# A change to a kernel

A Trainium2 kernel in raw Bass. Each change is traced through the code before it is run; then its result is given, and at the end why.

## The inputs

From the reference program:

~~~python
D_MODEL = 1024
BATCH = 1
SEQ = 512
DEPTH = 2
EPS = 1e-6
BLOCK = 128
MLA_HEADS = 8
MLA_Q_LORA = 256
MLA_KV_LORA = 128
MLA_NOPE = 64
MLA_ROPE = 32
MLA_V = 64
ROPE_BASE = 10000.0
DIL_HEADS = 8
DIL_HEAD_DIM = 64
DIL_PATTERNS = ((128, 1), (512, 4), (2048, 16))
SWA_Q_HEADS = 16
SWA_KV_HEADS = 2
SWA_HEAD_DIM = 64
SWA_WINDOW = 128
D_FF = -(-8 * D_MODEL // (3 * 256)) * 256
N_EVEN = (DEPTH + 1) // 2
N_ODD = DEPTH // 2
MIX_IN_A = MLA_Q_LORA + MLA_KV_LORA + MLA_ROPE
MIX_IN_B = 3 * DIL_HEADS * DIL_HEAD_DIM
MIX_IN = MIX_IN_A + MIX_IN_B
MIX_OUT = MLA_HEADS * MLA_V + DIL_HEADS * DIL_HEAD_DIM
MLA_QK = MLA_NOPE + MLA_ROPE
SWA_QKV = (SWA_Q_HEADS + 2 * SWA_KV_HEADS) * SWA_HEAD_DIM
SWA_OUT = SWA_Q_HEADS * SWA_HEAD_DIM
N_A = DEPTH // 2
N_B = DEPTH - N_A
GLA_HEADS = 4
GLA_DK = (D_MODEL // 2) // GLA_HEADS
GLA_DV = D_MODEL // GLA_HEADS
GLA_GATE_RANK = 16
GLA_TAU = 16.0
GLA_CHUNK = 64
GLA_SPLITS = list(np.cumsum(GLA_COLS)[:-1].tolist())
DIFF_HEADS = 8
def setup_inputs(seed=0):
    out = dict(first_inputs(seed))
    for name, value in second_inputs(seed + 1).items():
        if name != "x":
            out[name + "_2"] = value
    return out
def setup_inputs(seed=0):
    import zlib
    import numpy as np
    out = dict(_drawn_inputs(seed))
    spreads = {}
    factors = {'e_q_norm': 5.362,
     'e_kv_norm': 3.152,
     'a_head_norm_2': 5.027,
     'kv_norm_2': 6.968,
     'k_norm_2': 8.0,
     'b_norm_2': 8.0,
     'b_q_norm_2': 8.0,
     'b_head_norm_2': 7.574}
    for name, (base, spread) in spreads.items():
        noise = np.random.default_rng([zlib.crc32(name.encode()), seed]).standard_normal(out[name].shape)
        drawn = base * np.exp(spread * noise) if base else spread * noise
        out[name] = __import__('jax').numpy.asarray(drawn.astype(out[name].dtype))
    for name, factor in factors.items():
        out[name] = (out[name] * factor).astype(out[name].dtype)
    return out
~~~

## The kernel

This version passes the check below. Parts that the changes do not touch are left out, as marked.

~~~python
from contextlib import ExitStack
import numpy as np
import concourse.bass as bass
from concourse import mybir
F32 = mybir.dt.float32
F32R = mybir.dt.float32r
U32 = mybir.dt.uint32
ACT = mybir.ActivationFunctionType
ALU = mybir.AluOpType
P = 128
TOK = 512
TB = TOK // P
# ... lines 13 to 38 left out
        self.base, self.entries, self.count = base, entries, len(entries)
def same(base, array, elems, n, first=0):
# ... lines 41 to 51 left out
        self.sem, self.base = sem, base
# ... lines 53 to 63 left out
def _build(nc, dram, ctx):
# ... lines 65 to 68 left out
        st = make(chunks, *args)
# ... lines 70 to 72 left out
    W = dram
# ... lines 74 to 93 left out
    for layer in range(2):
        if layer == 1:
            st_dv = stage(same, W["w_b_v"], KD * 256, 4)
            st_diff = stage(same, W["w_b_qk"], KD * 256, 8)
# ... lines 98 to 173 left out
    ps = ctx.enter_context(nc.psum_tensor("ps", [P, 8, TOK], F32))
# ... lines 175 to 179 left out
    w_used = sem("w_used")
# ... lines 181 to 188 left out
    def sems(tag, names):
        return {n: sem(f"{tag}_{n}") for n in names.split()}
# ... lines 191 to 205 left out
    def round_weights(act, upto):
        for c in range(prepared["act"], min(upto + 1, len(CHUNKS))):
            elems, slot = CHUNKS[c][1], c % NS
            act.wait_ge(w_loaded[slot], 16 * (c // NS + 1))
            act.activation(wh[slot][:, 0:elems], raw[slot][:, 0:elems], ACT.Copy).then_inc(w_rounded, 1)
            prepared["act"] = c + 1
    def split_weights(dve, upto):
        for c in range(prepared["dve"], min(upto + 1, len(CHUNKS))):
            elems, slot = CHUNKS[c][1], c % NS
            dve.wait_ge(w_rounded, c + 1)
            dve.tensor_tensor(wl[slot][:, 0:elems], raw[slot][:, 0:elems],
                              wh[slot][:, 0:elems].bitcast(F32), ALU.subtract).then_inc(w_split, 1)
            prepared["dve"] = c + 1
# ... lines 219 to 237 left out
    norm_sems = sems("norm", "squared summed totaled logged rstd scaled rounded split")
    resid_sems = sems("resid", "added")
    up_sems = sems("up", "scaled acted made rounded split")
# ... lines 241 to 248 left out
    class Norm:
        def __init__(self, nt, src, outs, root):
            n = nt * len(outs)
            self.s = marks(norm_sems, dict(squared=nt, summed=nt, totaled=0, logged=1, rstd=1, scaled=n,
                                           rounded=n, split=n))
            self.nt, self.src, self.root = nt, src, root
            self.outs, self.bank = outs, T_BANK
    def norm_act(act, N, ready):
# ... lines 257 to 262 left out
        act.activation(N.root, ps[:, N.bank, :], ACT.Ln, bias=eps[:, 0:1],
                       scale=1.0 / (N.nt * P)).then_inc(s["logged"].sem, 1)
        wait_for(act, s["logged"], 1)
        act.activation(N.root, N.root, ACT.Exp, scale=-0.5).then_inc(s["rstd"].sem, 1)
        m = 0
        for hi, _, _ in N.outs:
            for t in range(N.nt):
                m += 1
                wait_for(act, s["scaled"], m)
                act.activation(hi[:, t, :], xf[:, (m - 1) % 2, :], ACT.Copy).then_inc(s["rounded"].sem, 1)
    def norm_dve(dve, N):
        s = N.s
        wait_for(dve, s["rstd"], 1)
        if s["split"].base:
            wait_for(dve, s["split"], 0)
        todo = [(hi, lo, g, t) for hi, lo, g in N.outs for t in range(N.nt)]
        def scale(m):
            _, _, g, t = todo[m]
            if m >= 2:
                wait_for(dve, s["split"], m - 1)
# ... lines 283 to 285 left out
        for m, (hi, lo, g, t) in enumerate(todo):
            if m + 1 < len(todo):
                scale(m + 1)
            wait_for(dve, s["rounded"], m + 1)
            dve.tensor_tensor(lo[:, t, :], xf[:, m % 2, :], hi[:, t, :].bitcast(F32),
                              ALU.subtract).then_inc(s["split"].sem, 1)
# ... lines 292 to 297 left out
    class Fold:
        def __init__(self, after, hi, lo, weight, inner=None, more=False, turn=False):
# ... lines 300 to 302 left out
            self.s = marks(norm_sems, dict(rounded=2 * KD if more else KD, split=2 * KD if more else KD,
                                           squared=k * steps, summed=k * (KD - 1), totaled=k, logged=k,
# ... lines 305 to 313 left out
    def high(act, F, hi, weight, t):
        act.activation(hi[:, t, :], h[:, t, :], ACT.Copy, scale=weight(t)).then_inc(F.s["rounded"].sem, 1)
    def low(dve, F, hi, lo, weight, t):
        dve.scalar_tensor_tensor(out=lo[:, t, :], in0=h[:, t, :], scalar=weight(t),
                                 in1=hi[:, t, :].bitcast(F32), op0=ALU.mult, op1=ALU.subtract)\
           .then_inc(F.s["split"].sem, 1)
# ... lines 320 to 335 left out
    def fold_dve(dve, F, n):
        R, s = F.after, F.s
        for t in range(n * R.nt, (n + 1) * R.nt):
            wait_for(dve, s["rounded"], t + 1)
# ... lines 340 to 366 left out
    def input_low(dve, F, t):
        wait_for(dve, F.s["rounded"], t + 1)
# ... lines 369 to 373 left out
    def input_act(act, F):
# ... lines 375 to 382 left out
        round_weights(act, 1)
    def input_dve(dve, F):
# ... lines 385 to 392 left out
        split_weights(dve, 1)
# ... lines 394 to 399 left out
    def root_act(act, F):
# ... lines 401 to 403 left out
        act.activation(to[:, :], ps[:, F.bank, :], ACT.Ln, bias=eps[:, 0:1], scale=1.0 / D)\
           .then_inc(s["logged"].sem, 1)
        wait_for(act, s["logged"], 1)
        act.activation(to[:, :], to[:, :], ACT.Exp, scale=-0.5).then_inc(s["rstd"].sem, 1)
        if F.inner:
            wait_for(act, s["scaled"], 2)
            act.activation(rstd[:, :], rstd[:, :], ACT.Ln, bias=eps[:, 0:1], scale=1.0 / D)\
               .then_inc(s["logged"].sem, 1)
            wait_for(act, s["logged"], 2)
# ... lines 413 to 432 left out
        def __init__(self, st, kt, nt, xs, ready, before=0, prev=None, flip=0):
# ... lines 434 to 452 left out
    def resid_first(pe, R, k):
        c = R.st.base
        if k == 0:
            pe.wait_ge(w_split, c + 1)
            banks_read(pe, R, 0)
        wait_for(pe, R.ready, max(1, k + 1 - R.before))
        return resid_tile(pe, R, c, k)
    def resid_pe(pe, R, done=0, late=0, between={}):
        def go(n, k):
            between.get((n, k), lambda: None)()
            if n == 0:
                last = resid_first(pe, R, k)
            else:
                if k == 0:
                    pe.wait_ge(w_split, R.st.base + n + 1)
                    banks_read(pe, R, n)
                last = resid_tile(pe, R, R.st.base + n, k)
            if k == R.kt - 1:
                last.then_inc(w_used, 1)
        order = [(0, k) for k in range(done, R.kt)]
        if late:
            cut = R.kt - late
            order = ([(0, k) for k in range(done, cut)] + [(1, k) for k in range(cut)]
                     + [(0, k) for k in range(cut, R.kt)] + [(1, k) for k in range(cut, R.kt)])
        for n, k in order:
            go(n, k)
        for n in range(2 if late else 1, R.st.count):
            for k in range(R.kt):
                go(n, k)
    def resid_act(act, R):
        def one(c, n):
            if R.fold:
                fold_act(act, R.fold, n)
            else:
                act.wait_ge(w_used, c + 1)
            round_weights(act, c + 2)
        each_chunk(R.st, one)
    def resid_dve(dve, R):
        def one(c, n):
            par = R.pair(c)
            dve.wait_ge(w_used, c + 1)
# ... lines 494 to 497 left out
            split_weights(dve, c + 2)
        each_chunk(R.st, one)
    class Up:
        def __init__(self, st, fold, swiglu, prev, root, flip):
# ... lines 502 to 504 left out
            self.s = marks(up_sems, dict(scaled=2 * st.count, acted=n, made=n if swiglu else 0, rounded=n, split=n))
# ... lines 506 to 510 left out
    def up_pe(pe, U):
        def one(c, n):
# ... lines 513 to 516 left out
            for k in range(KD):
                if n == 0:
                    wait_for(pe, U.fold.s["split"], k + 1)
# ... lines 520 to 522 left out
            last.then_inc(w_used, 1)
# ... lines 524 to 526 left out
    def up_act(act, U):
        s = U.s
        def one(c, n):
# ... lines 530 to 532 left out
            if U.swiglu:
                wait_for(act, s["scaled"], 2 * n + 1)
                act.activation(sq[:, par, :], sq[:, par, :], ACT.Silu).then_inc(s["acted"].sem, 1)
                round_weights(act, c + 2)
                wait_for(act, s["made"], n + 1)
                act.activation(at_tile(hidh, n), sq[:, 2 + par, :], ACT.Copy).then_inc(s["rounded"].sem, 1)
            else:
                for j in range(2):
                    wait_for(act, s["scaled"], 2 * n + j + 1)
                    wait_past(act, s["split"], 2 * n + j - 1)
                    act.activation(sq[:, 2 + j, :], sq[:, j, :], ACT.Square).then_inc(s["acted"].sem, 1)
                for j in range(2):
                    wait_for(act, s["acted"], 2 * n + j + 1)
                    act.activation(at_tile(hidh, 2 * n + j), sq[:, 2 + j, :], ACT.Copy).then_inc(s["rounded"].sem, 1)
                round_weights(act, c + 2)
        each_chunk(U.st, one)
    def up_dve(dve, U):
        s = U.s
        def one(c, n):
            par = U.pair(c)
            dve.wait_ge(w_used, c + 1)
            if n == 0 and U.root:
                wait_for(dve, *U.fold.root)
            if U.swiglu:
# ... lines 557 to 562 left out
                wait_past(dve, s["split"], n - 1)
                dve.tensor_tensor(sq[:, 2 + par, :], sq[:, par, :], xf[:, par, :],
                                  ALU.mult).then_inc(s["made"].sem, 1)
                split_weights(dve, c + 2)
                wait_for(dve, s["rounded"], n + 1)
                dve.tensor_tensor(at_tile(hidl, n), sq[:, 2 + par, :], at_tile(hidh, n).bitcast(F32),
                                  ALU.subtract).then_inc(s["split"].sem, 1)
            else:
# ... lines 571 to 575 left out
                for j in range(2):
                    wait_for(dve, s["rounded"], 2 * n + j + 1)
                    dve.tensor_tensor(at_tile(hidl, 2 * n + j), sq[:, 2 + j, :],
                                      at_tile(hidh, 2 * n + j).bitcast(F32), ALU.subtract).then_inc(s["split"].sem, 1)
                split_weights(dve, c + 2)
# ... lines 581 to 584 left out
    def latents_pe(pe):
        for n in range(2):
# ... lines 587 to 592 left out
            for k in range(KD):
                if n == 0:
                    wait_for(pe, f_attn0.s["split"], k + 1)
# ... lines 596 to 600 left out
            last.then_inc(w_used, 1)
            if n == 0:
                root_pe(pe, f_attn0)
    def dil_values_pe(pe, n, middle=lambda: None):
# ... lines 605 to 616 left out
        last.then_inc(w_used, 1)
    def dil_values_act(act, n):
        act.wait_ge(w_used, st_dilv.base + n + 1)
# ... lines 620 to 627 left out
    def latents_act(act):
        root_act(act, f_attn0)
        round_weights(act, st_dilv.base + 1)
# ... lines 631 to 634 left out
    def latents_dve(dve):
        wait_for(dve, *f_attn0.root)
        dve.wait_ge(w_used, st_ein.base + 1)
# ... lines 638 to 641 left out
        split_weights(dve, st_dilv.base)
        dve.wait_ge(w_used, st_ein.base + 2)
# ... lines 644 to 653 left out
        split_weights(dve, st_dilv.base + 1)
    rope_loaded = sem("rope_loaded")
    key_placed = sem("key_placed")
    att_sems = sems("att", "q_made q_staged k_staged v_staged scored masked exped inverted normed turned pt_copied "
                    "pv_done o_rounded o_taken es tab_loaded0 tab_loaded1")
    def att_counts(kind, pairs):
        two = 2 * pairs if kind == "mla" else pairs
        more = kind in ("dil", "swa")
        return dict(q_made=pairs if kind == "dil" else 0, q_staged=two, k_staged=0 if kind == "swa" else two,
# ... lines 663 to 671 left out
        A.kind, A.st, A.pairs, A.scale, A.first_out = kind, st, pairs, scale, first_out
# ... lines 673 to 706 left out
    def att_pe(pe, A, ready, R=None):
        s, kind = A.s, A.kind
        after = [lambda k=k: resid_first(pe, R, k) for k in range(KD - 1)] if R else []
        for sm, v in ready:
            wait_for(pe, sm, v)
        def tile(bank, w_h, w_l, col, x, ks, n=KD):
# ... lines 713 to 716 left out
        def pieces(p, st):
            if kind == "swa":
                c = A.st.base + p
                w_h, w_l = chunk_w(c, KD, P)
                def quarter(n):
# ... lines 722 to 725 left out
                    if n == 3:
                        last.then_inc(w_used, 1)
                return [lambda n=n: quarter(n) for n in range(4)]
            if kind == "dil":
                c = A.st.base + p
                def half(which, n):
# ... lines 732 to 737 left out
                    if n == 1:
                        last.then_inc(w_used if which else s["q_made"].sem, 1)
                return [lambda a=a, n=n: half(a, n) for a in range(2) for n in range(2)]
            c = A.st.base + 2 * p
            def queries():
# ... lines 743 to 750 left out
                last.then_inc(w_used, 1)
# ... lines 752 to 758 left out
            def values():
# ... lines 760 to 766 left out
                last.then_inc(w_used, 1)
# ... lines 768 to 793 left out
        def turn_p(p, hh, blocks):
            if kind == "swa":
                return turn_band(p, hh, blocks[0] // 2)
            for i in blocks:
                a, b = span(A, i)
                u = 8 * p + 4 * hh + i
                wait_for(pe, s["normed"], u + 1)
                wait_past(pe, s["pt_copied"], u - 1)
                for j in range((b - a) // P):
                    last = pe.transpose(ps[:, T_BANK + i % 2, j * P:(j + 1) * P],
                                        probs(A, hh, i)[:, j * P:(j + 1) * P], ident[:, :])
                last.then_inc(s["turned"].sem, 1)
# ... lines 806 to 826 left out
        def step(p, st, nx, prev):
# ... lines 828 to 843 left out
            turn_p(p, 0, (0, 1))
            some()
            turn_p(p, 0, (2, 3))
# ... lines 847 to 849 left out
            turn_p(p, 1, (0, 1))
            some()
            turn_p(p, 1, (2, 3))
# ... lines 853 to 861 left out
    def att_act(act, A, ready=()):
# ... lines 863 to 875 left out
        def values(p, st):
            act.wait_ge(w_used, A.st.base + 2 * p + 2)
            act.activation(A.v[st][:, :, :], ps[:, A0, :].rearrange("p (a b) -> p a b", a=TB),
                           ACT.Copy).then_inc(s["v_staged"].sem, 1)
        def project(p, st):
            if kind in ("dil", "swa"):
                load_table(p, st)
            if kind == "mla":
                keys(p, st)
                values(p, st)
                round_weights(act, A.st.base + 3)
# ... lines 887 to 924 left out
        def step(p, st, nx, prev):
# ... lines 926 to 930 left out
            if kind != "mla":
                round_weights(act, A.st.base + p + 2)
# ... lines 933 to 936 left out
            if nx and kind == "mla":
                values(nx[0], nx[1])
                round_weights(act, A.st.base + 2 * nx[0] + 3)
            copy_pt(p, 1)
        attention_steps(A.pairs, project, step, tail)
    def att_dve(dve, A, ready=()):
# ... lines 943 to 949 left out
        def rotate(p, st):
            dve.wait_ge(w_used, A.st.base + 2 * p + 1)
# ... lines 952 to 954 left out
        def keys(p, st):
            dve.wait_ge(w_used, A.st.base + p + 1)
            dve.tensor_tensor(A.k[st][:, :], ps[:, A1, :], rstd[:, :], ALU.mult).then_inc(s["k_staged"].sem, 1)
        def queries(p, st):
            if kind == "swa":
                dve.wait_ge(w_used, A.st.base + p + 1)
            else:
                wait_for(dve, s["q_made"], p + 1)
            dve.tensor_tensor(A.q[st][:, :], ps[:, A0, :], rstd[:, :], ALU.mult).then_inc(s["q_staged"].sem, 1)
        def project(p, st):
            if kind == "swa":
                neg_sinks(p, st)
                split_weights(dve, A.st.base + 1)
                queries(p, st)
            elif kind == "mla":
                rotate(p, st)
                split_weights(dve, A.st.base + 3)
# ... lines 972 to 1019 left out
        def step(p, st, nx, prev):
# ... lines 1021 to 1027 left out
            if kind != "mla":
                split_weights(dve, A.st.base + p + 2)
# ... lines 1030 to 1032 left out
            if nx and kind == "mla":
                split_weights(dve, A.st.base + 2 * nx[0] + 3)
# ... lines 1035 to 1050 left out
    def swa_kv_pe(pe):
# ... lines 1052 to 1054 left out
        for k in range(KD):
            wait_for(pe, f_attn1.s["split"], k + 1)
# ... lines 1057 to 1065 left out
        last.then_inc(w_used, 1)
    def swa_kv_act(act):
        root_act(act, f_attn1)
        act.wait_ge(w_used, st_okv.base + 1)
# ... lines 1070 to 1073 left out
        round_weights(act, st_swa.base + 1)
# ... lines 1075 to 1081 left out
    G = sems("gla", "tables z_taken pre_made biased absed exped1 logged combined scanned q_made "
             "q_taken k_taken v0_made v_taken g_taken cum_taken diff e ks qs products merged zeroed "
             "eb qe dlast elast kt_made kt_turned ktt_taken upd_made state out_made squared summed "
             "gated hlogged hrstd hy hy2 rounded split")
# ... lines 1086 to 1091 left out
    def gla_pieces(pe, hd):
        c = st_gla.base + 4 * hd
        def half(which, n):
# ... lines 1095 to 1103 left out
            if n == 1:
                last.then_inc(w_used if which else G["q_made"], 1)
        def value(t):
# ... lines 1107 to 1118 left out
            elif t == 3:
                last.then_inc(w_used, 1)
        def gate(j, n):
# ... lines 1122 to 1128 left out
            if n == 1:
                last.then_inc(w_used, 1)
# ... lines 1131 to 1133 left out
    def gla_gate_pe(pe):
# ... lines 1135 to 1137 left out
        for k in range(KD):
            wait_for(pe, f_a.s["split"], k + 1)
            last = mm3(pe, ps[:, 3, :], w_h[:, k, :], w_l[:, k, :], xh[:, k, :], xl[:, k, :],
                       k == 0, k == KD - 1)
        last.then_inc(w_used, 1)
# ... lines 1143 to 1153 left out
    def gla_gate_act(act):
# ... lines 1155 to 1159 left out
        round_weights(act, st_gla.base + 1)
# ... lines 1161 to 1170 left out
        act.activation(g_b[:, :, :], g_b[:, :, :], ACT.Ln, bias=1.0).then_inc(G["logged"], 1)
        round_weights(act, st_gla.base + 2)
        gla_values(act, 0, 0)
        round_weights(act, st_gla.base + 3)
        gla_values(act, 0, 1)
        round_weights(act, st_gla.base + 4)
    def gla_gate_dve(dve):
# ... lines 1178 to 1181 left out
        dve.wait_ge(w_used, st_z.base + 1)
# ... lines 1183 to 1185 left out
        split_weights(dve, st_gla.base + 1)
        dve.wait_ge(G["logged"], 1)
# ... lines 1188 to 1194 left out
        split_weights(dve, st_gla.base + 2)
        gla_begin(dve, 0)
        split_weights(dve, st_gla.base + 4)
        gla_gates(dve, 0)
    def gla_query(dve, hd):
        dve.wait_ge(G["q_made"], hd + 1)
# ... lines 1201 to 1204 left out
    def gla_key(dve, hd):
        dve.wait_ge(w_used, st_gla.base + 4 * hd + 1)
# ... lines 1207 to 1209 left out
    def gla_values(act, hd, j):
        if j == 0:
            act.wait_ge(G["v0_made"], hd + 1)
        else:
            act.wait_ge(w_used, st_gla.base + 4 * hd + 2)
# ... lines 1215 to 1220 left out
    def gla_gates(dve, hd):
        for j in range(2):
            dve.wait_ge(w_used, st_gla.base + 4 * hd + 3 + j)
# ... lines 1224 to 1241 left out
    def gla_pe(pe):
# ... lines 1243 to 1293 left out
        def out_tile(k):
            if k == 0:
                pe.wait_ge(G["g_taken"], 8)
            resid_first(pe, r_aout, k)
# ... lines 1298 to 1303 left out
    def gla_act(act):
        def square(hd):
            act.wait_ge(G["out_made"], 4 * hd + 4)
            wait_past(act, G["split"], 2 * hd)
# ... lines 1308 to 1315 left out
        def rounded(hd):
            for dv in range(2):
                act.wait_ge(G["hy2"], 2 * hd + dv + 1)
                act.activation(oh[:, 2 * hd + dv, :], g_y[:, dv, :], ACT.Copy).then_inc(G["rounded"], 1)
        def tail(hd, st):
            square(hd)
            root(hd)
            rounded(hd)
        def step(hd, st, nx, prev):
            for lv, s_ in enumerate(LEVELS):
# ... lines 1326 to 1335 left out
                if prev:
# ... lines 1337 to 1340 left out
                    elif lv == 3:
                        rounded(prev[0])
# ... lines 1343 to 1345 left out
                if lv == 2:
                    round_weights(act, st_gla.base + 4 * hd + 5)
                elif lv == 4:
                    round_weights(act, st_gla.base + 4 * hd + 6)
                elif lv == 6 and nx:
                    round_weights(act, st_gla.base + 4 * hd + 7)
# ... lines 1352 to 1356 left out
            if nx:
                gla_values(act, nx[0], 1)
                round_weights(act, st_gla.base + 4 * hd + 8)
# ... lines 1360 to 1366 left out
    def gla_dve(dve):
# ... lines 1368 to 1388 left out
        def split(hd):
            for dv in range(2):
                dve.wait_ge(G["rounded"], 2 * hd + dv + 1)
                to = oh[:, 2 * hd + dv, :]
                dve.tensor_tensor(ol[:, 2 * hd + dv, :], g_y[:, dv, :], to.bitcast(F32), ALU.subtract)\
                   .then_inc(G["split"], 1)
        def tail(hd, st):
            scale(hd)
            split(hd)
        def step(hd, st, nx, prev):
# ... lines 1399 to 1401 left out
            for lv, s_ in enumerate(LEVELS):
# ... lines 1403 to 1421 left out
                if lv == 3:
                    split_weights(dve, st_gla.base + 4 * hd + 5)
                elif lv == 5:
                    split_weights(dve, st_gla.base + 4 * hd + 6)
                if prev:
                    if lv == 2:
                        scale(prev[0])
                    elif lv == 3:
                        split(prev[0])
# ... lines 1431 to 1441 left out
            if nx:
                gla_begin(dve, nx[0])
                split_weights(dve, st_gla.base + 4 * hd + 7)
# ... lines 1445 to 1454 left out
            if nx:
                split_weights(dve, st_gla.base + 4 * hd + 8)
# ... lines 1457 to 1459 left out
    F = sems("diff", "v_staged v_placed q_made raw_staged squared sums_made logged rooted q_staged k_staged "
             "scored masked exped inverted p_scaled normed turned pt_copied pv_done o_taken")
    H = sems("hn", "squared summed logged rooted scaled rounded split")
    NHD = 8
# ... lines 1464 to 1475 left out
    def lambda_dve(dve):
        root_dve(dve, f_b)
        for t in range(KD):
            wait_for(dve, f_b.s["rounded"], KD + t + 1)
# ... lines 1480 to 1492 left out
    def diff_values_pe(pe):
        for n in range(4):
# ... lines 1495 to 1498 left out
            if n == 1:
                wait_for(pe, f_b.s["logged"], 1)
            last_pair = r_mlp[1].pair(st_dv.base - 1)
            for k in range(KD):
                if n == 0:
                    wait_for(pe, f_b.s["split"], k + 1)
                for t in (1, 3, 2 - 2 * last_pair, 2 * last_pair):
                    if n == 0 and k == 0:
                        wait_for(pe, r_mlp[1].added, KD if t == 2 * last_pair else KD - 1)
                    last = mm3(pe, ps[:, 4 * (n % 2) + t, 0:256], xh[:, k, t * P:(t + 1) * P],
                               xl[:, k, t * P:(t + 1) * P], w_h[:, k, :], w_l[:, k, :],
                               k == 0, k == KD - 1)
                if n == 0 and k == 3:
                    root_pe(pe, f_b)
            last.then_inc(w_used, 1)
    def diff_values_act(act, n):
        act.wait_ge(w_used, st_dv.base + n + 1)
        if n == 0:
            wait_for(act, *f_b.turned)
        for t in range(TB):
            act.activation(f_vo[:, 2 * n:2 * n + 2, t * P:(t + 1) * P],
                           ps[:, 4 * (n % 2) + t, 0:256].rearrange("p (a b) -> p a b", a=2), ACT.Copy,
                           scale=roots[:, t:t + 1]).then_inc(F["v_staged"], 1)
        round_weights(act, st_dv.base + n + 2)
    def diff_pe(pe):
        def half(p, st, which, n):
            c = st_diff.base + p
            w_h, w_l = chunk_w(c, KD, 256)
            if n == 0 and which == 0:
                pe.wait_ge(w_split, c + 1)
                if p == 0:
                    pe.wait_ge(F["v_staged"], 12)
                    wait_for(pe, f_b.s["split"], 2 * KD)
            if n == 0:
                wait_past(pe, F["logged"], 2 * p - 1 + which)
            x = (xh, xl) if which else (f_kh, f_kl)
            for k in range(4 * n, 4 * n + 4):
                last = mm3(pe, ps[:, which, :], w_h[:, k, which * P:(which + 1) * P],
                           w_l[:, k, which * P:(which + 1) * P], x[0][:, k, :], x[1][:, k, :],
                           k == 0, k == KD - 1)
            if n == 1:
                last.then_inc(w_used if which else F["q_made"], 1)
        def sums(p, which):
            pe.wait_ge(F["squared"], 2 * p + which + 1)
            pe.wait_ge(F["raw_staged"], 2 * p + which + 1)
            pe.matmul(ps[:, which, :], blockones[:, :], sq[:, which, :], start=True, stop=True)\
              .then_inc(F["sums_made"], 1)
        def scores(p, st, rows_of):
            if rows_of[0] == 0:
                pe.wait_ge(F["q_staged"], p + 1)
                pe.wait_ge(F["k_staged"], p + 1)
                if p == 0:
                    pe.wait_ge(F["v_staged"], 16)
            for i in rows_of:
                for hh in range(2):
                    n = 2 * i + hh
                    wait_past(pe, F["masked"], 8 * p + n - 2 if n > 4 else 8 * (p - 1) + min(n + 4, 8))
                    rows = slice(64 * hh, 64 * hh + 64)
                    pe.matmul(ps[:, F_BANK[n], 0:(i + 1) * P], FQ[st][rows, i * P:(i + 1) * P],
                              FK[st][rows, 0:(i + 1) * P], start=True, stop=True).then_inc(F["scored"], 1)
        def turn_p(p, st, blocks):
            for i in blocks:
                u = TB * p + i
                pe.wait_ge(F["normed"], u + 1)
                wait_past(pe, F["pt_copied"], u - 1)
                pe.wait_ge(F["masked"], clip(8 * (p + 1) + 2, 8 * NHD))
                for j in range(i + 1):
                    last = pe.transpose(ps[:, T_BANK + i % 2, j * P:(j + 1) * P],
                                        f_probs(st, i)[:, j * P:(j + 1) * P], ident[:, :])
                last.then_inc(F["turned"], 1)
        def pv(p):
            pe.wait_ge(F["pt_copied"], TB * (p + 1))
            wait_past(pe, H["logged"], p)
            pe.wait_ge(F["v_placed"], p + 1)
            for j in range(TB):
                last = pe.matmul(ps[:, O_BANK, j * P:TOK], f_v[:, j * P:(j + 1) * P], f_pt[:, j, j * P:TOK],
                                 start=(j == 0), stop=(j == TB - 1))
            last.then_inc(F["pv_done"], 1)
        def head_sum(p):
            pe.wait_ge(F["o_taken"], p + 1)
            pe.wait_ge(H["squared"], p + 1)
            pe.matmul(ps[:, O_BANK, :], ones[:, :], sq[:, 0, :], start=True, stop=True)\
              .then_inc(H["summed"], 1)
# ... lines 1582 to 1590 stand in the diff
            if prev:
                turn_p(*prev, (0, 1))
            if nx:
# ... lines 1594 to 1607 stand in the diff
                sums(nx[0], 1)
        def before_four(p, st):
# ... lines 1610 to 1616 stand in the diff
                half(p, st, which, 0)
                half(p, st, which, 1)
            sums(p, 0)
            sums(p, 1)
        attention_steps(NHD, project, step, tail)
    def past_two(p):
        return p >= 2
    def clip(v, top):
        return min(v, top)
    def diff_act(act):
        def square(p, which):
            act.wait_ge(F["raw_staged"], 2 * p + which + 1)
            wait_past(act, F["sums_made"], 2 * p - 1 + which)
            if which == 0:
                wait_past(act, H["summed"], p - 2)
            act.activation(sq[:, which, :], f_raw[:, which, :], ACT.Square).then_inc(F["squared"], 1)
        def root(p, which):
            act.wait_ge(F["sums_made"], 2 * p + which + 1)
            wait_past(act, F["k_staged" if which else "q_staged"], p)
            if which == 0:
                wait_past(act, H["scaled"], p - 2)
            act.activation(sq[:, 2 + which, :], ps[:, which, :], ACT.Ln, bias=eps[:, 0:1],
                           scale=1.0 / 64).then_inc(F["logged"], 1)
            act.wait_ge(F["logged"], 2 * p + which + 1)
            act.activation(sq[:, 2 + which, :], sq[:, 2 + which, :], ACT.Exp, scale=-0.5)\
               .then_inc(F["rooted"], 1)
        def exps(p, st, rows_of):
            for i, hh in [(i, hh) for i in rows_of for hh in range(2)]:
                row = 4 * hh + i
                act.wait_ge(F["masked"], 8 * p + 2 * i + hh + 1)
                x = f_probs(2 if hh else st, i)
                act.activation(x, x, ACT.Exp, scale=-1.0, bias=nmax[:, row:row + 1],
                               accum_out=rsum[:, row:row + 1]).then_inc(F["exped"], 1)
        def copy_pt(p, blocks):
            for i in blocks:
                act.wait_ge(F["turned"], TB * p + i + 1)
                wait_past(act, F["pv_done"], p)
                act.activation(f_pt[:, 0:i + 1, i * P:(i + 1) * P],
                               ps[:, T_BANK + i % 2, 0:(i + 1) * P].rearrange("p (a b) -> p a b", a=i + 1),
                               ACT.Copy).then_inc(F["pt_copied"], 1)
        def place_values(p):
            act.wait_ge(F["v_staged"], 4 * (p // 2 + 1))
            wait_past(act, F["pv_done"], p)
            stand_alone(act.activation(f_v[:, :], at_tile(f_vo, p), ACT.Copy)).then_inc(F["v_placed"], 1)
        def output(p):
            act.wait_ge(F["pv_done"], p + 1)
            act.wait_ge(F["v_placed"], p + 1)
            stand_alone(act.activation(at_tile(f_vo, p), ps[:, O_BANK, :], ACT.Copy)).then_inc(F["o_taken"], 1)
        def output_square(p):
            act.wait_ge(F["sums_made"], clip(2 * p + 5, 2 * NHD))
            wait_past(act, H["summed"], p)
            act.activation(sq[:, 0, :], ps[:, O_BANK, :], ACT.Square).then_inc(H["squared"], 1)
        def head_root(p):
            act.wait_ge(H["summed"], p + 1)
            act.wait_ge(F["q_staged"], clip(p + 3, NHD))
            wait_past(act, H["scaled"], p)
            act.activation(sq[:, 2, :], ps[:, O_BANK, :], ACT.Ln, bias=eps[:, 0:1], scale=1.0 / P)\
               .then_inc(H["logged"], 1)
            act.wait_ge(H["logged"], p + 1)
# ... lines 1676 to 1691 stand in the diff
            if prev:
                copy_pt(prev[0], (0, 1))
# ... lines 1694 to 1707 stand in the diff
                root(nx[0], 1)
            if prev:
                output_square(prev[0])
        def tail(p, st):
            copy_pt(p, (0, 1))
            place_values(p)
            copy_pt(p, (2, 3))
            rounded(5)
            head_root(p - 1)
            rounded(6)
            output(p)
            output_square(p)
            head_root(p)
            rounded(7)
        def project(p, st):
            for which in range(2):
                square(p, which)
            for which in range(2):
                root(p, which)
        for n in range(4):
            diff_values_act(act, n)
        attention_steps(NHD, project, step, tail)
    def diff_dve(dve):
        def raw(p, which):
            if which == 0:
                dve.wait_ge(F["q_made"], p + 1)
            else:
                dve.wait_ge(w_used, st_diff.base + p + 1)
            wait_past(dve, F["k_staged" if which else "q_staged"], p)
            wait_past(dve, F["squared"], 2 * p - 1 + which)
            dve.tensor_tensor(f_raw[:, which, :], ps[:, which, :], rstd[:, :], ALU.mult)\
               .then_inc(F["raw_staged"], 1)
        def normed(p, st, which):
            to, g, nm = ((FQ[st], "q", "q_staged"), (FK[st], "k", "k_staged"))[which]
            dve.wait_ge(F["rooted"], 2 * p + which + 1)
            dve.scalar_tensor_tensor(out=to[:, :], in0=f_raw[:, which, :],
                                     scalar=gains[:, GAINS[g]:GAINS[g] + 1],
                                     in1=sq[:, 2 + which, :], op0=ALU.mult, op1=ALU.mult)\
               .then_inc(F[nm], 1)
        def mask(p, st, rows_of):
            wait_past(dve, F["exped"], 8 * p)
            wait_past(dve, F["normed"], TB * p)
            for i, hh in [(i, hh) for i in rows_of for hh in range(2)]:
                n = 2 * i + hh
                row = 4 * hh + i
                dve.wait_ge(F["scored"], 8 * p + n + 1)
                if hh == 0:
                    wait_past(dve, F["turned"], TB * (p - 2) + i + 1)
                stand_alone(dve.tensor_tensor_reduce(
                    f_probs(2 if hh else st, i), ps[:, F_BANK[n], 0:(i + 1) * P],
                    f_causal[:, TOK - (i + 1) * P:TOK], -0.125, 3e38, ALU.add, ALU.min,
                    nmax[:, row:row + 1])).then_inc(F["masked"], 1)
        def norm(p, st):
            dve.wait_ge(F["exped"], 8 * p + 8)
            dve.reciprocal(rinv[:, 0:8], rsum[:, 0:8]).then_inc(F["inverted"], 1)
            dve.wait_ge(F["inverted"], 2 * p + 1)
            dve.tensor_scalar(lamr, rinv[:, 4:8], lam[:, 7:8], None, ALU.mult).then_inc(F["inverted"], 1)
            for i in range(TB):
                dve.tensor_scalar(f_probs(st, i), f_probs(st, i), rinv[:, i:i + 1], None,
                                  ALU.mult).then_inc(F["p_scaled"], 1)
            dve.wait_ge(F["inverted"], 2 * p + 2)
            for i in range(TB):
                dve.wait_ge(F["p_scaled"], TB * p + i + 1)
                dve.scalar_tensor_tensor(out=f_probs(st, i), in0=f_probs(2, i), scalar=lamr[:, i:i + 1],
                                         in1=f_probs(st, i), op0=ALU.mult, op1=ALU.add)\
                   .then_inc(F["normed"], 1)
        def head_scale(p):
            dve.wait_ge(H["rooted"], p + 1)
            dve.wait_ge(H["squared"], p + 1)
            dve.scalar_tensor_tensor(out=at_tile(f_vo, p), in0=at_tile(f_vo, p), scalar=lam[:, 5:6],
                                     in1=sq[:, 2, :], op0=ALU.mult, op1=ALU.mult).then_inc(H["scaled"], 1)
        def split(*tiles):
            for t in tiles:
                dve.wait_ge(H["rounded"], t + 1)
                dve.tensor_tensor(f_kl[:, t, :], f_vo[:, t, :], f_kh[:, t, :].bitcast(F32), ALU.subtract)\
# ... lines 1783 to 1803 stand in the diff
            split(6)
            head_scale(p)
            split(7)
        def project(p, st):
            for which in range(2):
                raw(p, which)
            for which in range(2):
                normed(p, st, which)
        split_weights(dve, st_diff.base + 1)
        attention_steps(NHD, project, step, tail)
    def halves(stages, fold, swiglu, kt):
        flip = stages[0][0].base % 2
        ups, downs = [], []
        for up, down in stages:
            ups.append(Up(up, fold, swiglu, downs[-1] if downs else fold.after, not downs, flip))
            downs.append(Resid(down, kt, 1, (hidh, hidl), ups[-1].s["split"], prev=ups[-1], flip=flip))
        return ups, downs
    f_ffn, f_mlp, u_ffn, r_ffn, u_mlp, r_mlp = [], [], [], [], [], []
    def add_ffn(layer, after):
        f_ffn.append(Fold(after, xh, xl, gain(f"ffn{layer}")))
        ups, downs = halves(st_ffn[2 * layer:2 * layer + 2], f_ffn[-1], True, KF)
        u_ffn.extend(ups)
        r_ffn.extend(downs)
    def add_mlp(layer, after):
        f_mlp.append(Fold(after, xh, xl, gain(f"mlp{layer}")))
        ups, downs = halves(st_mlp[2 * layer:2 * layer + 2], f_mlp[-1], False, KH)
        u_mlp.extend(ups)
        r_mlp.extend(downs)
    f_attn0 = Fold(None, xh, xl, gain("attn0"), turn=True)
    n_cq = Norm(2, lambda t: lraw[:, t, :], [(e_cqh, e_cql, GAINS["e_q"])], e_q1[:, 0, :])
    n_ck = Norm(1, lambda t: lraw[:, 2 + t, :], [(e_ckh, e_ckl, GAINS["e_kv"])], e_q1[:, 0, :])
    r_eout = Resid(st_eout, KD, 2, (oh, ol), a_dil.s["o_taken"], before=4)
    add_ffn(0, r_eout)
    f_attn1 = Fold(r_ffn[1], xh, xl, gain("attn1"), turn=True)
    r_oout = Resid(st_oout, KD, 2, (oh, ol), a_swa.s["o_taken"])
    add_ffn(1, r_oout)
    f_a = Fold(r_ffn[3], xh, xl, lambda t: fin_a[:, t:t + 1], inner=gain("final"), turn=True)
    r_aout = Resid(st_aout, KD, 2, (oh, ol), G["split"])
    add_mlp(0, r_aout)
    f_b = Fold(r_mlp[1], xh, xl, gain("kv"), more=True, turn=True)
    r_bout = Resid(st_bout, KD, 2, (f_kh, f_kl), H["split"])
    add_mlp(1, r_bout)
    CONSTS = 6
    @block.sync
    def _(sp):
        x_t = dram["x_t"].rearrange("p (a b) -> p a b", a=KD)
        def load_x(j):
            sp.dma_start(h[:, 2 * j:2 * j + 2, :], x_t[:, 2 * j:2 * j + 2, :]).then_inc(x_loaded[j], 16)
        def load_w(c):
            array, elems, at = CHUNKS[c]
            wait_past(sp, w_used, c - NS + 1)
            sp.dma_start(raw[c % NS][:, 0:elems], array[at]).then_inc(w_loaded[c % NS], 16)
        sp.dma_start(gains[:, :], dram["gains"]).then_inc(gains_loaded, 16)
        load_x(0)
        sp.dma_start(raw[0][:, 0:HALF], W["w_e_in"][0][:, 0:HALF]).then_inc(w_first, 16)
        load_x(1)
        sp.dma_start(raw[0][:, HALF:SLOT], W["w_e_in"][0][:, HALF:SLOT]).then_inc(w_loaded[0], 16)
        load_x(2)
        load_x(3)
        load_w(1)
        sp.dma_start(ident[:, :], dram["ident"]).then_inc(const_loaded, 16)
        sp.dma_start(kc_tab, dram["rope_k"][0]).then_inc(rope_loaded, 16)
        sp.dma_start(ks_tab, dram["rope_k"][1]).then_inc(rope_loaded, 16)
        load_w(2)
        sp.dma_start(e_causal[:, :], dram["tab_causal"]).then_inc(const_loaded, 16)
        sp.dma_start(e_ropeq[:, :], dram["rope_q"]).then_inc(const_loaded, 16)
        sp.dma_start(blockones[:, :], dram["blockones"]).then_inc(const_loaded, 16)
        for c in range(3, len(CHUNKS)):
            load_w(c)
        out = dram["out_t"].rearrange("p (a b) -> p a b", a=KD)
        for t in range(KD):
            wait_for(sp, r_mlp[3].added, t + 1)
            sp.dma_start(out[:, t, :], h[:, t, :]).then_inc(out_stored, 16)
        sp.wait_ge(out_stored, 16 * KD)
    @block.tensor
    def _(pe):
        pe.wait_ge(consts_made, 2)
        latents_pe(pe)
        dil_values_pe(pe, 0)
        norm_pe(pe, n_cq)
        dil_values_pe(pe, 1, lambda: norm_pe(pe, n_ck))
        pe.wait_ge(const_loaded, 64)
        att_pe(pe, a_mla, [(n_cq.s["split"], 2), (n_ck.s["split"], 1), (key_placed, 4)])
        att_pe(pe, a_dil, [], r_eout)
        resid_pe(pe, r_eout, KD - 1)
        for layer in range(2):
            if layer == 1:
                swa_kv_pe(pe)
                att_pe(pe, a_swa, [(kv_taken, TB + 1)], r_oout)
                resid_pe(pe, r_oout, KD - 1)
            for half in range(2):
                up_pe(pe, u_ffn[2 * layer + half])
                resid_pe(pe, r_ffn[2 * layer + half])
        gla_gate_pe(pe)
        gla_pe(pe)
        resid_pe(pe, r_aout, 6)
        for layer in range(2):
# ... lines 1901 to 1903 left out
            for half in range(2):
                up_pe(pe, u_mlp[2 * layer + half])
                resid_pe(pe, r_mlp[2 * layer + half])
    @block.scalar
    def _(act):
# ... lines 1909 to 1913 left out
        round_weights(act, st_mla.base)
        norm_act(act, n_ck, [])
        dil_values_act(act, 0)
        round_weights(act, st_mla.base + 1)
# ... lines 1918 to 1933 left out
        for layer in range(2):
# ... lines 1935 to 1938 left out
            resid_act(act, (r_aout, r_bout)[layer])
# ... lines 1940 to 1944 left out
    def _(dve):
# ... lines 1946 to 1953 left out
        split_weights(dve, st_mla.base)
        norm_dve(dve, n_ck)
        split_weights(dve, st_mla.base + 1)
# ... lines 1957 to 1970 left out
        for layer in range(2):
            if layer == 1:
                lambda_dve(dve)
                diff_dve(dve)
                resid_dve(dve, r_bout)
# ... lines 1976 to 2077 left out
    both = np.concatenate([a["b_w_q_2"][0], a["w_kv_2"]], axis=1)
# ... lines 2079 to 2110 left out
~~~

## The check

Each version is built for the chip and then run in the instruction-level simulator with its race detector on. The run must end, and the outputs must be finite and agree with the reference within bounds. A version can fail by a data race, a semaphore race, a deadlock, NaN or inf, wrong values, a read of memory that it has not written, or a refusal by the build. The simulator fills memory that was never written with NaN and refuses most reads of bytes that still belong to an earlier tile. The race detector takes semaphore waits and drains, with what follows from them, as order. Queue order serves between TensorE's matmuls and transposes, except in the row-tile case below; on another engine it does not order a compute instruction's write after an earlier compute instruction's read, whatever the distance. It also counts as data races, when nothing orders them, two engines on one PSUM bank and 32-partition quadrant, reads included; two matmuls from different row tiles of one tiling mode into one bank and quadrant; and two Pool instructions in which different Q7 cores both read or both write the same 16 partitions, the cores being counted from each operand's start partition. A wait on an engine's compute instruction covers its earlier compute instructions. Most reads of SBUF or PSUM bytes last written under another tensor's name are refused, padding included.

## Change 1, to the kernel above

~~~diff
--- before.py
+++ after.py
@@ -1582,9 +1582,14 @@
         def step(p, st, nx, prev):
             if nx:
                 half(*nx[:2], 0, 0)
+            else:
+                pe.wait_ge(F["logged"], 2 * NHD)
+                resid_first(pe, r_bout, 0)
             scores(p, st, (0, 1))
             if nx:
                 half(*nx[:2], 0, 1)
+            else:
+                resid_first(pe, r_bout, 1)
             if past_two(p):
                 head_sum(p - 2)
             scores(p, st, (2, 3))
@@ -1594,14 +1599,13 @@
                 half(*nx[:2], 1, 0)
                 sums(nx[0], 0)
             else:
-                resid_first(pe, r_bout, 0)
-                resid_first(pe, r_bout, 1)
+                resid_first(pe, r_bout, 2)
             if prev:
                 turn_p(*prev, (2, 3))
             if nx:
                 half(*nx[:2], 1, 1)
             else:
-                resid_first(pe, r_bout, 2)
+                resid_first(pe, r_bout, 3)
             if prev:
                 pv(prev[0])
             if nx:
@@ -1610,7 +1614,7 @@
             head_sum(p - 1)
             turn_p(p, st, (0, 1))
         def tail(p, st):
-            resid_pe(pe, r_bout, 3, 1, {(0, 4): lambda: before_four(p, st), (0, 5): lambda: turn_p(p, st, (2, 3)),
+            resid_pe(pe, r_bout, 4, 1, {(0, 4): lambda: before_four(p, st), (0, 5): lambda: turn_p(p, st, (2, 3)),
                                         (0, 6): lambda: pv(p), (1, 2): lambda: head_sum(p)})
         def project(p, st):
             for which in range(2):
@@ -1676,16 +1680,15 @@
             act.activation(sq[:, 2, :], sq[:, 2, :], ACT.Exp, scale=-0.5).then_inc(H["rooted"], 1)
         def rounded(*tiles):
             for t in tiles:
-                act.wait_ge(w_used, st_diff.base + NHD)
+                act.wait_ge(F["q_made"], NHD)
                 act.wait_ge(H["scaled"], t + 1)
                 act.activation(f_kh[:, t, :], f_vo[:, t, :], ACT.Copy).then_inc(H["rounded"], 1)
         def step(p, st, nx, prev):
             exps(p, st, (0, 1))
-            round_weights(act, st_diff.base + p + 2)
             if nx:
                 square(nx[0], 0)
             else:
-                rounded(0, 1)
+                rounded(2)
             if past_two(p):
                 head_root(p - 2)
             exps(p, st, (2, 3))
@@ -1694,14 +1697,17 @@
             if nx:
                 root(nx[0], 0)
             else:
-                rounded(2)
+                rounded(3)
             if prev:
                 place_values(prev[0])
                 copy_pt(prev[0], (2, 3))
+            if p == NHD - 2:
+                rounded(0, 1)
+            round_weights(act, st_diff.base + p + 2)
             if nx:
                 square(nx[0], 1)
             else:
-                rounded(3, 4)
+                rounded(4)
             if prev:
                 output(prev[0])
             if nx:
@@ -1783,21 +1789,26 @@
                    .then_inc(H["split"], 1)
         def step(p, st, nx, prev):
             mask(p, st, (0, 1))
-            split_weights(dve, st_diff.base + p + 2)
             if nx:
                 raw(nx[0], 0)
+            else:
+                split(2)
             mask(p, st, (2, 3))
-            if not nx:
-                split(0, 1)
             if past_two(p):
                 head_scale(p - 2)
+            if not nx:
+                split(3)
             norm(p, st)
             if nx:
                 normed(nx[0], nx[1], 0)
                 raw(nx[0], 1)
+            else:
+                split(4)
+            if p == NHD - 2:
+                split(0, 1)
+            split_weights(dve, st_diff.base + p + 2)
+            if nx:
                 normed(nx[0], nx[1], 1)
-            else:
-                split(2, 3, 4)
         def tail(p, st):
             split(5)
             head_scale(p - 1)
~~~

### Trace

1. Hunks in order.
 - PE `step`: at p=7 it waits `F["logged"]` for 16 and runs `resid_first(…,0)` before `scores(7,(0,1))`. k=1 follows those scores; k=2 and k=3 take the old places of k=0,1 and k=2.
 - PE `tail`: `done` goes from 3 to 4.
 - ACT `rounded`: the guard changes from `w_used` base+8 to `F["q_made"]` 8. It touches f_kh and f_vo.
 - ACT `step`: `rounded(0,1)` moves to step 6; tiles 2, 3, 4 are spread over step 7; `round_weights` comes later.
 - DVE `step`: `split(0,1)` moves to step 6, between `raw(7,1)` and `normed(7,1)`; splits 2, 3, 4 are spread over step 7; `split_weights` comes later. It touches f_kl, wl and `H["split"]`.

2. Is f_kh free at `q_made` 8? `x = (xh, xl) if which else (f_kh, f_kl)` shows that only which=0 reads f_kh and f_kl. The last such matmul, `half(7,0,1)`, carries the eighth `q_made`; the wait covers the PE instructions before it. The which=1 halves read xh and xl. DVE writes f_kl only after `H["rounded"]` t+1, which follows the same wait. The weaker guard is sufficient for both arrays.

3. Is the data for `rounded` ready? Tile t needs `H["scaled"]` t+1. `head_scale(0)` runs in DVE step 2, (1) in step 3, (2) in step 4, (3) in step 5, (4) in step 6. Step 6 rounds 0 and 1; step 7 rounds 2, 3, 4; the tail keeps 5, 6, 7. The increments of `rounded` and `split` remain in order 0 to 7, so `H["split"]` k+1 still means tile k.

4. Which banks does `resid_first(0)` write before the scores? The bank table of Resid and `banks_read` are left out. The old code issued k=0 behind `turn_p(6,(0,1))`, whose masked wait is min(58,64)=58. It did not cover masks 59 to 64, which read the later score banks. The first chunk likely lies outside those banks. The new wait on `logged` names the last readers of banks 0 and 1, which fits a first chunk there.
   Are banks 0 and 1 themselves disjoint from the scores? `half(nx,0,0)` opens bank 0, scores follow, then `half(nx,0,1)` continues it. `half(nx,1,0)` begins bank 1 without a masked wait. So neither is a score bank, and partial sums left open there survive scores, transposes and pv. The PSUM page clears bits only in the bank written.

5. Does `logged` 16 cover every reader of banks 0 and 1? There are two `Ln` increments per head, so 16 includes `root(7,1)`'s read of bank 1. `root(7,0)` precedes it. DVE `raw(7,·)` was finished before `sums`, through `raw_staged` 15 and 16, and `sums_made` precedes each Ln. The old ordering through `k_staged` 8 is not needed. No engine is left on those banks.

6. Are the weights present? Chunk base+8 needs `w_split` base+9. ACT step 6 calls `round_weights(base+8)` and DVE step 6 calls `split_weights(base+8)`, both before PE step 7 needs it. Middle trip p=3: PE needs chunk base+4 in step 3, prepared in step 2; step 3 prepares base+5. First trip p=0: chunk base+1 comes from `diff_values_act(3)` and from the DVE call before the loop.
   `load_w` waits `w_used` c-NS+1. For NS=2 (the tightest double buffer) chunk base+8 needs base+7, given by `half(6,1,1)` in PE step 5. Chunk base+9 needs base+8, from PE step 6. No load depends on a later step.

7. Step 6 for a cycle. PE `half(7,0,·)` gives `q_made` 8, and `head_sum(4)` follows. ACT: `square(7,0)`, `head_root(4)`, exps, `copy_pt(5,(0,1))`, `root(7,0)` on `sums_made` 15. DVE: `raw(7,0)`, masks, `head_scale(4)`, `norm(6)`, `normed(7,0)`, `raw(7,1)` on `w_used` base+8.
   PE reaches `half(7,1,1)` through `turn_p(5,(2,3))`, which needs `pt_copied` 21 and then 22; both come from `copy_pt(5,(0,1))`. ACT `rounded(0,1)` needs `turned` 24 before it, from the same turn, and nothing of DVE later than `head_scale(4)`. Then DVE `split(0,1)` passes, and `split_weights` waits only for ACT's `round_weights`.
   ACT `square(7,1)` needs `raw_staged` 16, issued before the splits. `output(5)` needs `pv_done` 6; `pv(5)` needs `pt_copied` 24, `v_placed` 6 and `H["logged"]` 5, all earlier. `sums(7,1)` needs `squared` 16. `root(7,1)` gives `logged` 16, then `normed(7,1)`. The chain ends.

8. Step 7. PE k=0 and k=1 need `H["split"]` 1 and 2, from step 6. The scores need `k_staged` 8, independent of PE step 7. ACT runs exps then `rounded(2)`; DVE runs the first masks then `split(2)`. `head_root(5)` needs `head_sum(5)`, issued after PE k=1.
   `split(3)` waits `rounded(3)`, behind `copy_pt(6,(0,1))`. Those turns need `normed` 25 and 26 from DVE step 6 and masked 58, which precede `split(3)`. ACT's second exps need masked 64, also before it. PE k=2 needs split 3, so `turn_p(6,(2,3))` follows. `copy_pt(6,(2,3))` precedes `rounded(4)`, so `split(4)` passes. PE k=3 needs split 4, issued without PE's next steps.

9. Tail: with `done=4` and `late=1`, cut=7; the order is (0,4) to (0,6), (1,0) to (1,6), (0,7), (1,7). Tiles 0 to 3 are issued exactly once. The hooks (0,4), (0,5), (0,6), (1,2) all still exist. `turn_p(7,(2,3))` runs before tile 5, which frees ACT for `rounded(5)`. `pv(7)` needs `H["logged"]` 7 from `head_root(6)`, after `rounded(5)`; tile 6 then waits for split 7. Chunk 1 needs `w_split` base+10, prepared in step 7.

10. Did the moved weight waits carry order for others? DVE same-engine overwrites: rinv, lamr and probs are guarded by `wait_past(F["normed"], TB*p)`, nmax by `exped` 8p, f_raw by `q_staged`/`k_staged` and `squared`. ACT: sq[0] and sq[1] by `sums_made` and `H["summed"]`, sq[2] by `q_staged` and `H["scaled"]`, f_pt and f_v by `pv_done`. rsum: exps of p wait for masks issued after `mask(p)` had waited for all of `normed` p-1. Every guard is explicit and none was removed.

11. New positions of splits: they read f_vo, which DVE itself scaled. `rounded` waited for `scaled`, then split waits for `rounded`, so the write is complete. Tile t of f_vo has no later writer. Operand forms are unchanged.

12. Weighing: no fault was found. The riskiest new access is the PE write of the first output banks ahead of `scores(7)`, closed by `pe.wait_ge(F["logged"], 2 * NHD)`. The residual doubt is the unseen bank table. The forecast is a pass.

Verdict before the run: it passes the check (chance of passing: 88 in 100).

### Result

The version passed the check. It also gave the right result on a Trainium2 chip.

## Why change 1 passed

A near version failed with a data race:

~~~text
PsumBankConflict: PSUM bank conflict (core 0): PE WRITE(ps) and the earlier Activation READ(ps) both use PSUM bank 1, partitions 0-31, and nothing orders them: the earlier instruction is Activation instruction #1079 and engine PE is only synchronized with Activation instructions through #1077.
Prior Instruction I-14861 : ACT Activation wait:S[diff_k_staged]>=7 out=[dt.float32@sq_set+1536:[[2048, 128], [1, 512]]] in=[dt.float32@ps_set+512:[[4096, 128], [1, 512]], dt.float32@eps_set:[[1, 128], [1, 1]], 0.015625, 0] func=ActivationFunctionType.Ln  update:S[diff_logged]++1
[cut]
~~~

From that version to this one:

~~~diff
--- before.py
+++ after.py
@@ -1584,4 +1584,5 @@
                 half(*nx[:2], 0, 0)
             else:
+                pe.wait_ge(F["logged"], 2 * NHD)
                 resid_first(pe, r_bout, 0)
             scores(p, st, (0, 1))
~~~

The easiest place to break is PE's last `step`, where `resid_first(pe, r_bout, 0)` now runs ahead of `scores(p, st, (0, 1))`. Before the change it followed those scores. Their `pe.wait_ge(F["k_staged"], p + 1)` at p=7 meant `normed(7, …, 1)` had finished, hence `rooted` 16, hence both `Ln` reads of `root(7, …)`. The early call loses that cover.

The line that replaces it is `pe.wait_ge(F["logged"], 2 * NHD)`. Each head adds two to `F["logged"]`, so 16 includes the `Ln` of `root(7, 1)`, which reads bank 1. ACT runs in order, so it also covers the bank 0 read.

The near version differs only in lacking that line. Its message names Activation #1079, instruction I-14861. It is an `Ln` with scale 0.015625 (1/64), input `ps_set+512` and wait `diff_k_staged` ≥ 7, which is `root(7, 1)`. PE was synchronized only through #1077. That is likely `square(7, 1)`, known through `squared` 16 in `sums(7, 1)`, with `output(5)` between. The PE instruction is not printed; it is likely the first matmul of `resid_first(…, 0)` into bank 1.

The deciding rule is the checker's bank and quadrant rule, shown by the message. The PSUM page makes the same pair a hardware error when the two accesses happen at once.

The trace in hindsight. The forecast was right. Step 5 decided it, by counting `logged` 16 against both `Ln` reads. No step's conclusion is found false, but step 4 miscounts the old cover. Before the old k=0, `scores(7, …, (2, 3))` had itself waited for `F["masked"]` 61 (`8 * p + n - 2` at n=7), and `resid_first` waits for `H["split"]` 1, which the old DVE step gave in `split(0, 1)`, after `mask(p, st, (2, 3))`, so masks 59 to 64 were all covered there. Step 4 rested on the left-out bank table and `banks_read`, and inferred the first chunk's banks. The near version's message confirms that PE writes bank 1 there, and the simulator pass closes the doubt about unordered score-bank readers, for the simulator. Step 6 took NS as 2 without a printed value; the pass shows no deadlock with the real one. Step 5's words that the ordering through `k_staged` 8 "is not needed" hold only because of the added wait: without it the near version raced.

To carry over. When a PE write into a reused PSUM bank is moved ahead of another PE block, list the waits inside that block that had covered the bank's last ACT or DVE reader. Check that a wait now before the write covers that reader, by the reader's own count or by a later one that proves it complete, as `k_staged` 8 did before the change.
